# A change to a kernel

A Trainium2 kernel in raw Bass. Each change is traced through the code before it is run; then its result is given, and at the end why.

## The inputs

From the reference program:

~~~python
D_MODEL = 1024
BATCH = 1
SEQ = 128
DEPTH = 1
DEC_BATCH = 1
DEC_SEQ = 128
PAST_LEN = 128
GRID_W = 64
POOL_WIDTH = 512
POOL_GROUPS = 4
POOL_GROUP_DIM = POOL_WIDTH // POOL_GROUPS
POOL_WINDOWS = (2, 4, 8, 16)
RWKV_WIDTH = 512
RWKV_HEAD_SIZE = 64
RWKV_HEADS = RWKV_WIDTH // RWKV_HEAD_SIZE
DECAY_LORA = 64
AAA_LORA = 64
GATE_LORA = 128
N_EXPERTS = 32
TOP_K = 4
D_FF = 1024
SWIGLU_ALPHA = 1.702
SWIGLU_LIMIT = 7.0
RMS_EPS = 1e-6
GN_EPS = 1e-5 * RWKV_HEAD_SIZE
N_MOD = 6
OFF_R = POOL_WIDTH
OFF_MERGE = OFF_R + 3 * RWKV_WIDTH + 2 * DECAY_LORA + 2 * AAA_LORA + GATE_LORA
IN_COLS = OFF_MERGE + 2 * D_MODEL
SHIFT_COLS = OFF_MERGE - OFF_R
kernel_name = "pool_birwkv7_moe_prefix_dit"
~~~

The reference program's inputs, by name, type and shape:

~~~text
x_prompt: float32 [1, 128, 1024]
x_sample: float32 [1, 128, 1024]
state_fwd: float32 [1, 1, 8, 64, 64]
state_bwd: float32 [1, 1, 8, 64, 64]
c: float32 [1, 1024]
c_ctx: float32 [1024]
w_mod: float32 [1, 1024, 6144]
b_mod: float32 [1, 6144]
norm_mix_w: float32 [1, 1024]
w_in: float32 [1, 1024, 4480]
b_merge: float32 [1, 2048]
pool_w: float32 [1, 4, 128, 128]
pool_scale: float32 [1, 512]
w_pool_out: float32 [1, 512, 1024]
shift_mu: float32 [1, 1920]
decay_w0: float32 [1, 2, 512]
decay_w2: float32 [1, 2, 64, 512]
iclr_a0: float32 [1, 2, 512]
iclr_a2: float32 [1, 2, 64, 512]
gate_w2: float32 [1, 128, 512]
k_k: float32 [1, 512]
k_a: float32 [1, 512]
r_k: float32 [1, 8, 64]
ln_x_w: float32 [1, 512]
ln_x_b: float32 [1, 512]
w_rwkv_out: float32 [1, 512, 1024]
w_o: float32 [1, 1024, 1024]
norm_ffn_w: float32 [1, 1024]
router_w: float32 [1, 1024, 32]
router_b: float32 [1, 32]
expert_w_gu: float32 [1, 32, 1024, 2048]
expert_b_gu: float32 [1, 32, 2048]
expert_w_down: float32 [1, 32, 1024, 1024]
expert_b_down: float32 [1, 32, 1024]
norm_final_w: float32 [1024]
~~~

## The kernel

This version passes the check below. Parts that the changes do not touch are left out, as marked.

~~~python
import concourse.bass as bass
from concourse import mybir
from contextlib import ExitStack
F32 = mybir.dt.float32
I32 = mybir.dt.int32
U32 = mybir.dt.uint32
ALU = mybir.AluOpType
ACT = mybir.ActivationFunctionType
AX = mybir.AxisListType
P = 128
D = 1024
T = 128
NS = 2
TT = NS * T
# ... lines 15 to 24 left out
NE = 32
FF = 1024
SLOTS = 64
EXTRA = 16
ITEMS = NE + EXTRA + 1
DECAY = 0.6065306597126334
LIMIT = 7.0
ALPHA = 1.702
RMS_EPS = 1e-6
GN_EPS = 1e-5 * HS
RING = 12
FRING = 8
CW = 2048
# ... lines 38 to 43 stand in the diff
ORDER = [12, 13, 14, 4, 5, 6, 7, 0, 1, 2, 3, 8, 9, 10, 11]
POS = {t: n for n, t in enumerate(ORDER)}
def front_chunks():
    out, at = [], {}
    def add(kind, i, slot):
        if kind == "A":
            out.append(("w_mod", D * (i // MC), D, 2 * (i % MC), slot, ("moda_mm", i + 1)))
        elif kind == "B":
            out.append(("w_mod", D * (2 + i // MC), D, 2 * (i % MC), slot, ("modb_mm", i + 1)))
        elif kind == "R":
# ... lines 54 to 96 left out
def trunk_kernel(nc, A, O, scratch):
    ctx = ExitStack()
    sems = {}
    def S(name):
        if name not in sems:
            sems[name] = ctx.enter_context(nc.semaphore(name))
        return sems[name]
# ... lines 104 to 106 left out
    ident = sb("ident", [P, P])
    ones = sb("ones", [P, P])
    upp = sb("upp", [P, P])
# ... lines 110 to 146 left out
    qr = sb("qr", [P, 2, NS, NT, 2, T])
    bt = sb("bt", [P, 2, NS, NT, T])
    kt_ = sb("kt_", [P, 2, NS, NT, T])
# ... lines 150 to 164 left out
    tri = em[:, 512:512 + 2 * (T + 1)].rearrange("p (d t) -> p d t", d=2)
# ... lines 166 to 207 left out
    bdn = area[:, 512:1024]
    bdg = area[:, 3072:4096].rearrange("p (s n) -> p s n", s=NS)
    gt2 = [spare[:], poolw[:].rearrange("p g t -> p (g t)")]
# ... lines 211 to 219 left out
    act_ = pmT[:].rearrange("p c t -> p (c t)")[:, 0:512]
    actT = pmT[:].rearrange("p c t -> p (c t)")[:, 512:1024].rearrange("p (j h s) -> p j h s", j=4, h=2)
    ysb = [kk[:].rearrange("p c t -> p (c t)")[:, 0:512], raw[:].rearrange("p c t -> p (c t)")[:, 512:1024]]
    combT = kk[:, 3, :].rearrange("p (s t) -> p s t", s=NS)
    pwt = kk[:].rearrange("p c t -> p (c t)")[:, 512:768].rearrange("p (i t) -> p i t", i=NS)
    p2 = vt[:, 0, 0:256].rearrange("p (i s) -> p i s", i=NS)
    pw = vt[:, 0, 256:512].rearrange("p (i s) -> p i s", i=NS)
    sele = vt[:, 1, 0:SLOTS]
# ... lines 228 to 234 left out
    comb = sb("comb", [P, NS, NE])
    tick = sb("tick", [P, 1])
    rank = sb("rank", [P, NS, NE])
    cst = vt[:, 1, SLOTS:SLOTS + NS * NE].rearrange("p (s e) -> p s e", s=NS)
# ... lines 239 to 241 left out
    cnt = sb("cnt", [NE, 8])
    fl = sb("fl", [NE, 3])
    posc = sb("posc", [NE, 3])
    oh16 = sb("oh16", [NE, 3, EXTRA])
    e16 = sb("e16", [NE, 2, EXTRA])
    item = sb("item", [1, ITEMS + 1], I32)
    base = sb("base", [P, ITEMS])
    fstat = sb("fstat", [P, 4])
    banks = [ctx.enter_context(nc.psum_tensor(f"bank{i}", [P, 512], F32)) for i in range(8)]
# ... lines 251 to 263 left out
    AFTER = {n: i + 1 for names in (
        ("prmT", "xnT", "prbT", "pcnt", "gate0", "gate1", "s0", "norm", "inorm", "vt0", "vt1", "rk", "pooled", "mixed"),
        ("grow", "mean", "var", "istd", "shift", "shiftb", "logits", "rank", "pos", "list")) for i, n in enumerate(names)}
    DONE = {n: i + 1 for i, n in enumerate(("shift", "rws", "sqsum", "r2", "sel", "top", "extra", "e16", "comb", "combT", "items"))}
# ... lines 268 to 270 left out
    def _(sp):
# ... lines 272 to 324 left out
        def expert_unit(e, u):
            if u < GU_UNITS:
                src = A["expert_w_gu"][0][bass.ds(e, 1), 2 * P * u:2 * P * (u + 1), :].rearrange("o (p i) n -> p (o i n)", i=2)
            else:
                r = 4 * P * (u - GU_UNITS)
                src = A["expert_w_down"][0][bass.ds(e, 1), r:r + 4 * P, :].rearrange("o (p i) n -> p (o i n)", i=4)
# ... lines 331 to 351 left out
        def expert(it, e):
            for u in range(NU):
                sp.wait_ge(S("chunk_used"), it * NU + (u + 1 - NU))
                expert_unit(e, u)
        with sp.Fori(1, NE - 1) as it:
            expert(it, it)
        sp.wait_ge(S("late_dve"), DONE["items"])
        n_items = sp.value_load(item[0:1, ITEMS:ITEMS + 1], min_val=NE, max_val=NE + EXTRA)
        with sp.Fori(NE - 1, n_items) as it:
            expert(it, sp.value_load(item[0:1, bass.ds(it, 1)], min_val=0, max_val=NE - 1))
# ... lines 362 to 366 left out
    def _(pool):
        g = nc.gpsimd
        n = [0]
        def step(ins):
            n[0] += 1
            ins.then_inc(S("pool_step"), 1)
            pool.wait_ge(S("pool_step"), n[0])
# ... lines 374 to 376 left out
        def keep(dst, src, pattern, op, fill, b=0, cm=1):
            step(g.affine_select(out=dst, in_=src, compare_op=op, fill=fill, base=b, pattern=pattern,
                                 channel_multiplier=cm))
        def build_spread():
            step(g.memset(spread[:], 0.0))
            for q in range(NT):
                ins = g.affine_select(out=spread[:].rearrange("p (h c) -> p h c", h=2), in_=spread[:].rearrange("p (h c) -> p h c", h=2),
                                      compare_op=ALU.not_equal, fill=1.0, base=-32 * q, pattern=[[-1, 2], [0, HS]], channel_multiplier=1)
# ... lines 385 to 387 left out
        step(g.memset(ident[:], 0.0))
        step(g.memset(ones[:], 1.0))
        keep(ident[:], ident[:], [[-1, P]], ALU.not_equal, 1.0)
# ... lines 391 to 394 left out
        keep(upp[:], ones[:], [[1, P]], ALU.is_gt, 0.0, cm=-1)
        keep(mqr[:, 0, 0, :], ones[:], [[1, P]], ALU.is_gt, 0.0, cm=-1)
        keep(mqr[:, 0, 1, :], ones[:], [[1, P]], ALU.is_ge, 0.0, cm=-1)
        keep(mqr[:, 1, 0, :], ones[:], [[-1, P]], ALU.is_gt, 0.0)
        keep(mqr[:, 1, 1, :], ones[:], [[-1, P]], ALU.is_ge, 0.0)
        step(g.memset(rowlo[0:HS, :], 1.0))
        step(g.memset(hsum[:], 0.0))
        for h in range(2):
            r = slice(h * HS, (h + 1) * HS)
# ... lines 404 to 409 left out
        for i, w in enumerate(WINDOWS):
            keep(pband[:, i, :], ones[:], [[-1, P]], ALU.is_ge, 0.0, b=w // 2)
            keep(pband[:, i, :], pband[:, i, :], [[1, P]], ALU.is_gt, 0.0, b=w // 2, cm=-1)
        signal(g.memset(base[:], 1.0), "consts_ready", MASKS)
        build_spread()
        step(g.iota(iotai[:], [[0, 2], [1, SLOTS]], base=0, channel_multiplier=0))
        step(g.tensor_copy(iota2[:], iotai[:]))
        step(g.iota(iotai[:], [[0, P]], base=0, channel_multiplier=1))
        step(g.tensor_copy(eidx[:], iotai[:]))
        step(g.tensor_copy(iota3[:], iota2[:, 0:3]))
        step(g.iota(item[:, 0:NE], [[1, NE]], base=0, channel_multiplier=0))
        step(g.memset(item[:, NE:ITEMS + 1], 0))
        signal(g.tensor_scalar(thr3[:], iota2[:, 0:3], float(SLOTS), float(SLOTS), ALU.mult, ALU.add), "consts_ready", LISTS)
        pool.wait_ge(S("pu_mm"), 2)
        signal(g.memset(ring[:, 0:2, :], 0.0), "yz_ready", 1)
        def bonus(j):
            src = (bt, kt_)[j]
            for d in range(2):
                g.tensor_tensor(bfin[:, d, :, :], src[:, d, 0, :, :], fin[:, d, :].unsqueeze(2).to_broadcast([P, NT, T]),
                                ALU.mult).then_inc(S("bf_ready"), 1)
        pool.wait_ge(S("front_mm"), AFTER["rk"])
# ... lines 431 to 442 left out
        for h in range(2):
            r = slice(h * HS, (h + 1) * HS)
# ... lines 445 to 452 left out
        for h in range(2):
            pool.dma_start(gt2[1][h * SLOTS:(h + 1) * SLOTS, :],
                           scratch[1, 1:2, h * 512:(h + 1) * 512].to_broadcast([SLOTS, 512])).then_inc(S("gt2_in"), 16)
# ... lines 456 to 458 left out
        for h in range(2):
            pool.dma_start(gt2[0][h * SLOTS:(h + 1) * SLOTS, :],
                           scratch[1, 0:1, h * 512:(h + 1) * 512].to_broadcast([SLOTS, 512])).then_inc(S("gt2_in"), 16)
        for r in range(4):
            pool.dma_start(bgu[r * NE:(r + 1) * NE, :], A["expert_b_gu"][0][:, r * 512:(r + 1) * 512]).then_inc(S("bgu_in"), 16)
        for r in range(4):
            pool.dma_start(bdn[r * NE:(r + 1) * NE, :], A["expert_b_down"][0][:, (r // 2) * 512:(r // 2 + 1) * 512]).then_inc(S("bdn_in"), 16)
    @block.tensor
    def _(pe):
        mm = nc.tensor.matmul
        tr = nc.tensor.transpose
        pe.wait_ge(S("consts_ready"), IDENT)
        pe.wait_ge(S("rows_a_in"), 96)
        tr(banks[0][:, 0:96], rows_a[:], ident[0:96, 0:96]).then_inc(S("front_mm"), 1)
        for s in range(NS):
            pe.wait_ge(S("xn_ready"), s + 1)
            for k in range(KT):
                b = banks[1 + k // 2]
                last = tr(b[:, (k % 2) * TT + s * T:(k % 2) * TT + (s + 1) * T], xn[:, s, k * P:(k + 1) * P], ident[:])
# ... lines 478 to 503 left out
        tr(banks[0][:, 128:183], rows_b[:], ident[0:55, 0:55]).then_inc(S("front_mm"), 1)
# ... lines 505 to 527 left out
        mm(banks[5][:, :], ones[:], pband[:].rearrange("p g t -> p (g t)"), start=True, stop=True).then_inc(S("front_mm"), 1)
# ... lines 529 to 544 left out
        def decay_mm():
# ... lines 546 to 548 left out
            for s in range(NS):
                for d in range(2):
                    r = slice(d * HS, (d + 1) * HS)
                    last = mm(banks[4 + 2 * d + s][:, :], pr[r, 12, s * T:(s + 1) * T], w2[d][r, :], start=True, stop=True)
                last.then_inc(S("z_done"), 1)
        def iclr_mm():
            pe.wait_ge(S("mix_done"), POS[13] + 1)
            for j in range(2):
                pe.wait_ge(S("zb_ready"), j + 3)
                for q in (2 * j, 2 * j + 1):
                    for d in range(2):
                        r = slice(d * HS, (d + 1) * HS)
# ... lines 561 to 570 left out
        def state_in_turn():
            pe.wait_ge(S("state_in"), 128)
            pe.wait_ge(S("a_ready"), 3)
            for d in range(2):
                for q in range(NT):
                    i = d * NT + q
                    last = tr(banks[6][:, i * HS:(i + 1) * HS], s0raw[:, d, q, :], ident[0:HS, 0:HS])
            last.then_inc(S("front_mm"), 1)
        def cum(i):
# ... lines 580 to 585 left out
            for q in range(2):
                last = mm(banks[CUM_BANK[i]][:, q * 256:q * 256 + T + 1], sig[:, d, s, (2 * t2 + q) * P:(2 * t2 + q + 1) * P],
# ... lines 588 to 595 left out
        def inorm_mm():
# ... lines 597 to 599 left out
            for q in range(NT):
                r = slice(32 * q, 32 * q + 32)
                last = mm(banks[4 + q][:, 0:TT], spread[r, :], hst[r, :], start=True, stop=True)
            last.then_inc(S("front_mm"), 1)
        def u_mats(s, d):
# ... lines 605 to 608 left out
            for q in range(NT):
                for h in range(2):
                    r = slice(h * HS, (h + 1) * HS)
# ... lines 612 to 614 left out
                    last = mm(banks[U_BANK[n][h]][:, q * T:(q + 1) * T], one, two, start=True, stop=True)
            last.then_inc(S("umat_mm"), 1)
        def vt_turn():
            pe.wait_ge(S("umat_ev"), 8)
            pe.wait_ge(S("mix_done"), RTILES)
            for s in range(NS):
                for q in range(NT):
                    last = tr(banks[6 + s][:, q * P:(q + 1) * P], pr[:, 8 + q, s * T:(s + 1) * T], ident[:])
# ... lines 623 to 629 left out
        def pool_proj(c):
# ... lines 631 to 633 left out
            for s in range(NS):
                for k in range(KT):
                    last = mm(banks[s][:, 256 * c:256 * c + 256], hnT[:, k, s * T:(s + 1) * T], w[:, k, :],
                              start=(k == 0), stop=(k == KT - 1))
            last.then_inc(S("pu_mm"), 1)
        def pool_mm():
            pe.wait_ge(S("utok_ready"), 2)
            pe.wait_ge(S("vt_ready"), 2)
            for gi in range(4):
                for s in range(NS):
                    last = mm(banks[6 + gi // 2][:, (gi % 2) * TT + s * T:(gi % 2) * TT + (s + 1) * T],
# ... lines 645 to 653 left out
        def states_turn(j):
            pe.wait_ge(S("pooled_ready"), 2)
            for d in range(2):
# ... lines 657 to 659 left out
                for q in range(NT):
                    last = tr(banks[6 + d][:, q * P:(q + 1) * P], bfin[:, d, q, :], ident[:])
# ... lines 662 to 731 left out
        def m5(n):
# ... lines 733 to 736 left out
            for q in range(NT):
                for a in range(2):
                    r = slice(a * HS, (a + 1) * HS)
                    last = mm(banks[n % 2][r, q * HS:(q + 1) * HS], Um[r, 4 * n + q, r], Ym[r, 4 * n + q, r], start=True, stop=True)
            last.then_inc(S("m5_mm"), 1)
        def x5(n):
# ... lines 743 to 750 left out
            for q in range(NT):
                for a in range(2):
                    r, c = slice(a * HS, (a + 1) * HS), slice(a * HS + 32, (a + 1) * HS)
# ... lines 754 to 757 left out
        LO, HI = slice(0, HS), slice(HS, P)
# ... lines 759 to 787 left out
        def kq(s, d):
# ... lines 789 to 793 left out
            for q in range(NT):
                for h in range(2):
                    r = slice(h * HS, (h + 1) * HS)
                    last = mm(banks[2 + h][:, q * T:(q + 1) * T], bt[r, d, s, q, :], qr[r, d, s, q, 1, :], start=True, stop=True)
            last.then_inc(S("kq_mm"), 1)
        def kq_state(s, d):
            n = 2 * s + d
            for p in range(2):
# ... lines 802 to 809 left out
                for q in (2 * p, 2 * p + 1):
                    for h in range(2):
                        r = slice(h * HS, (h + 1) * HS)
# ... lines 813 to 815 left out
        def z(s, d):
# ... lines 817 to 826 left out
            for q in range(NT):
# ... lines 828 to 830 left out
                for h in range(2):
                    o = slice((2 * q + h) * HS, (2 * q + h + 1) * HS)
# ... lines 833 to 844 left out
        def y(s):
            pe.wait_ge(S("u_ev"), 2 * s + 2)
            pe.wait_ge(S("kq_ev"), 12 * s + 12)
            for q in range(NT):
                for d in range(2):
                    for h in range(2):
                        o = banks[0][h * HS:(h + 1) * HS, q * T:(q + 1) * T]
                        mm(o, vt[:, s, (2 * q + h) * HS:(2 * q + h + 1) * HS], kqm(s, d)[:, h, q, 1, :], start=(d == 0), stop=False)
                    for h in range(2):
                        o = banks[0][h * HS:(h + 1) * HS, q * T:(q + 1) * T]
                        last = mm(o, us[:, d, q, h, :], qbm(s)[:, d, h, q, :], start=False, stop=(d == 1 and s == 0))
                    if s == 1:
                        for h in range(2):
                            r = slice(h * HS, (h + 1) * HS)
                            last = mm(banks[0][r, q * T:(q + 1) * T], s0p[:, d * NT + q, h, :], qr[:, d, s, q, 1, :], start=False, stop=(d == 1))
# ... lines 860 to 869 left out
        def grow_turn():
            pe.wait_ge(S("gcol_ready"), 1)
            pe.wait_ge(S("bk_ready"), 4)
            tr(banks[6][0:64, 0:P], gcol[:].rearrange("p g s k -> p (g s k)"), ident[:]).then_inc(S("late_mm"), 1)
# ... lines 874 to 908 left out
        last.then_inc(S("late_mm"), 1)
# ... lines 910 to 925 left out
        last.then_inc(S("late_mm"), 1)
# ... lines 927 to 929 left out
        for q in range(NT):
            r = slice(32 * q, 32 * q + 32)
            last = mm(banks[4 + q][:, 0:TT], spread[r, :], hst[r, :], start=True, stop=True)
        last.then_inc(S("late_mm"), 1)
# ... lines 934 to 938 left out
        last.then_inc(S("late_mm"), 1)
        branch("RO", kk, "rout_mm", range(KT))
        pe.wait_ge(S("late_dve"), DONE["shift"])
        mm(banks[7][:, NE:NE + NS * NE], ones[0:NE, :], lg[0:NE, :, :].rearrange("p s e -> p (s e)"), start=True, stop=True).then_inc(S("late_mm"), 1)
        def x1_turn(c):
            for s in range(NS):
                pe.wait_ge(S("wo_used"), 2 * c + s + 1)
                for k in (2 * c, 2 * c + 1):
                    last = tr(banks[XT[2 * (c % 2) + k % 2]][:, s * T:(s + 1) * T], x[:, s, k * P:(k + 1) * P], ident[:])
            last.then_inc(S("x1t_mm"), 1)
        def logits(c):
            pe.wait_ge(S("x1a_ready"), c + 1)
            pe.wait_ge(S("x1d_ready"), c + 1)
            for k in (2 * c, 2 * c + 1):
                for s in range(NS):
                    last = mm(banks[4 + s][:, 0:NE], hnT[:, k, s * T:(s + 1) * T], rws[:, s, k, :], start=(k == 0), stop=(k == KT - 1))
            return last
        def start_sums(j):
            s, h = j // 2, j % 2
            mm(banks[j][:, :], ident[:], x[:, s, h * 512:(h + 1) * 512], start=True, stop=True)
        pe.wait_ge(S("rout_used"), KT)
        for c in range(4):
            arrived(pe, AT["WO", c])
            for s in range(NS):
# ... lines 963 to 965 left out
                for k in range(KT):
                    last = mm(banks[n % 2][:, 0:256], ms[:, k, s * T:(s + 1) * T], ring_in(AT["WO", c])[:, k, :],
# ... lines 968 to 971 left out
            if c == 1:
                pe.wait_ge(S("late_dve"), DONE["rws"])
# ... lines 974 to 976 left out
        logits(3).then_inc(S("late_mm"), 1)
        for j in range(3):
            start_sums(j)
        pe.wait_ge(S("late_dve"), DONE["sel"])
        mm(banks[6][:, 0:2 * NE], upp[:], sel[:].rearrange("p s e -> p (s e)"), start=True, stop=True)
        mm(banks[6][:, NE:2 * NE], ones[:], sel[:, 0, :], start=False, stop=True, skip_group_check=True)
        for s in range(NS):
            last = mm(banks[7][0:NE, 64:65], sel[:, s, :], ones[:, 0:1], start=(s == 0), stop=(s == 1))
        last.then_inc(S("late_mm"), 1)
        def gather(first=False):
            for s in range(NS):
                if first:
                    pe.wait_ge(S("x2_ready"), s + 1)
                for h in range(2):
                    last = mm(banks[6][h * SLOTS:(h + 1) * SLOTS, :], p2[:, s, 0:SLOTS], x2t[:, s, h * 512:(h + 1) * 512],
                              start=(s == 0), stop=(s == NS - 1))
            last.then_inc(S("gathered"), 1)
        def gather_turn():
            for jj in range(2):
                for i in range(2):
# ... lines 997 to 1003 stand in the diff
                last = mm(b[h * SLOTS:(h + 1) * SLOTS, :], sele[q, :], bgu[q, :], start=True, stop=False)
            return last
        pe.wait_ge(S("bgu_in"), 64)
        pe.wait_ge(S("sele_ready"), 1)
        up_bias(L, 2)
        up_bias(G, 0).then_inc(S("sele_used"), 1)
        pe.wait_ge(S("sel_ready"), 1)
        gather(first=True)
        pe.wait_ge(S("late_dve"), DONE["extra"])
        mm(banks[7][0:NE, 65:66], upp[0:NE, 0:NE], cnt[:, 1:2], start=True, stop=True)
        mm(banks[7][:, 66:67], ones[0:NE, :], cnt[:, 1:2], start=True, stop=True).then_inc(S("late_mm"), 1)
        pe.wait_ge(S("xgt_ready"), 1)
        gather_turn()
        start_sums(3)
        def list_mm():
            pe.wait_ge(S("late_dve"), DONE["e16"])
            mm(banks[7][:, 96:96 + EXTRA], eidx[0:NE, :], e16[:, 0, :], start=True, stop=True)
            mm(banks[7][:, 128:128 + EXTRA], ones[0:NE, :], e16[:, 1, :], start=True, stop=True)
            pe.wait_ge(S("late_dve"), DONE["comb"])
            for s in range(NS):
                for h in range(2):
                    last = mm(banks[7][h * SLOTS:h * SLOTS + NE, 256 + s * T:256 + (s + 1) * T], comb[:, s, :], ident[:], start=True, stop=True)
            last.then_inc(S("late_mm"), 1)
        def down_bias():
            pe.wait_ge(S("late_dve"), DONE["combT"])
            for s in range(NS):
                for h in range(2):
                    r = slice(h * SLOTS, h * SLOTS + NE)
                    mm(banks[2 * s + h][:, :], combT[r, s, :], bdg[r, s, :], start=False, stop=True, skip_group_check=True)
        def up_part(u, b, o):
            w = ring[:, 2 * u:2 * u + 2, :]
            for i in range(2):
                for h in range(2):
# ... lines 1037 to 1064 stand in the diff
                pe.wait_ge(S(f"slot{j}_full"), it * 16 + 16 * (FRONT_USES[j] + 1))
# ... lines 1066 to 1088 stand in the diff
        with pe.Fori(NE - 1, n_items) as it:
            expert(it)
    @block.scalar
    def _(act):
        af = nc.scalar.activation
        act.wait_ge(S("x_in"), 32)
        act.wait_ge(S("consts_ready"), IDENT)
        for s in range(NS):
            af(junk[:, s, :], x[:, s, :], ACT.Square, accum_out=stat[:, s:s + 1]).then_inc(S("sq_done"), 1)
        act.wait_ge(S("sq_done"), 2)
# ... lines 1099 to 1101 left out
        for g in range(2):
            act.wait_ge(S("moda_mm"), MC * (g + 1))
            af(mrow_a[:, g, :], banks[MODA_BANK[g]][:, 0:TT], ACT.Copy).then_inc(S("mrow_ready"), 1)
        act.wait_ge(S("front_mm"), AFTER["xnT"])
        act.wait_ge(S("moda_ready"), 1)
        for k in range(4):
            for s in range(NS):
                o = (k % 2) * TT + s * T
                last = af(hnT[:, k, s * T:(s + 1) * T], banks[1 + k // 2][:, o:o + T], ACT.Identity,
                          bias=moda[:, 0, k, s:s + 1], scale=moda[:, 1, k, s:s + 1])
            last.then_inc(S("hna_ready"), 1)
        def raw_out(n):
# ... lines 1114 to 1116 left out
            af(raw[:, n % 4, :], banks[n % 2][:, 0:TT], ACT.Copy).then_inc(S("raw_copied"), 1)
        def b_out(r):
            act.wait_ge(S("modb_mm"), MC * (r + 1))
            af(mrow_b[:, r, :], unit_bank(2 * r), ACT.Copy).then_inc(S("fill_used"), 1)
        def b_turn_out(r):
            act.wait_ge(S("modbt_mm"), r + 1)
            af(modt[:, r, :, :].rearrange("p (j h) s -> p h j s", h=2),
               unit_bank(2 * r + 1).rearrange("p (h j s) -> p h j s", h=2, j=MG)[:, :, :, 0:NS], ACT.Copy).then_inc(S("fill_used"), 1)
# ... lines 1125 to 1139 left out
        def gate_out(j):
            act.wait_ge(S("front_mm"), AFTER["gate0"] + j)
            af(gate[:, 2 * j:2 * j + 2, :].rearrange("p c t -> p (c t)"), banks[4 + j][:, :], ACT.Copy).then_inc(S("gate_ready"), 1)
        def cum_out(i):
# ... lines 1144 to 1147 left out
            excl, incl = ps[:, :, d:d + T], ps[:, :, 1 - d:1 - d + T]
            af(qr[:, d, s, 2 * t2:2 * t2 + 2, 0, :], excl, ACT.Exp, scale=-DECAY)
            af(qr[:, d, s, 2 * t2:2 * t2 + 2, 1, :], incl, ACT.Exp, scale=-DECAY)
            if s == 1:
                af(pms[:, d * NT + 2 * t2:d * NT + 2 * t2 + 2], ps[:, :, d * T], ACT.Exp, scale=DECAY)
# ... lines 1153 to 1169 left out
        act.wait_ge(S("front_mm"), AFTER["s0"])
        af(s0t[:].rearrange("p i v -> p (i v)"), banks[6][:, :], ACT.Copy).then_inc(S("s0_ready"), 1)
# ... lines 1172 to 1184 left out
        act.wait_ge(S("front_mm"), AFTER["norm"])
# ... lines 1186 to 1197 left out
        for s in range(NS):
            af(utok[:, s, :], banks[s][:, :], ACT.Copy).then_inc(S("utok_ready"), 1)
        for s in range(NS):
            act.wait_ge(S("front_mm"), AFTER["vt0"] + s)
            af(vt[:, s, :], banks[6 + s][:, :], ACT.Copy).then_inc(S("vt_ready"), 1)
# ... lines 1203 to 1206 left out
        act.wait_ge(S("front_mm"), AFTER["pooled"])
        for j in range(2):
            af(pooled[:, 2 * j:2 * j + 2, :].rearrange("p g t -> p (g t)"), banks[6 + j][:, :], ACT.Copy).then_inc(S("pooled_ready"), 1)
        merge_out(2)
        merge_out(3)
        def states_out(j):
            act.wait_ge(S("rkk_ready"), 1)
            for d in range(2):
                act.wait_ge(S("bk_done"), 2 * j + d + 1)
                af(bkt[:, j, d, :], banks[6 + d][:, :], ACT.Copy).then_inc(S("bk_ready"), 1)
        states_out(0)
        act.wait_ge(S("front_mm"), AFTER["mixed"])
        for j in range(2):
            for g in (2 * j, 2 * j + 1):
                last = af(pmT[:, g, :], banks[4 + j][:, (g % 2) * TT:(g % 2 + 1) * TT], ACT.Copy, scale=prb[:, 15 + g:16 + g])
# ... lines 1222 to 1227 left out
        def m5_out(n):
            act.wait_ge(S("m5_mm"), n + 1)
            af(mt5[:, n, :, :].rearrange("p q t -> p (q t)"), banks[n % 2][:, 0:TT], ACT.Copy).then_inc(S("m5_ev"), 1)
        def yt5_out(n):
            act.wait_ge(S("x5_mm"), n + 1)
            for a in range(2):
                r, c = slice(a * HS, a * HS + 32), slice(a * HS + 32, (a + 1) * HS)
                last = af(YTm[r, 4 * n:4 * n + 4, c], banks[4 + n % 2][r, 0:TT].rearrange("p (q t) -> p q t", q=NT)[:, :, 32:HS], ACT.Copy, scale=-1.0)
# ... lines 1236 to 1242 left out
        LO, HI = slice(0, HS), slice(HS, P)
        def m6_out(s, d):
            act.wait_ge(S("m6_mm"), 2 * s + d + 1)
            af(mt6[HI, s, d, :, :].rearrange("p i t -> p (i t)"), banks[d][HI, :], ACT.Copy).then_inc(S("m6_ev"), 1)
        def x6_out(s, d):
            act.wait_ge(S("x6_mm"), 2 * s + d + 1)
            ms_ = slice(16 * s + 8 * d, 16 * s + 8 * d + 8)
# ... lines 1250 to 1253 left out
            af(dst, ps.rearrange("p (i t) -> p i t", i=2 * NT), ACT.Copy, scale=-1.0).then_inc(S("x6_ev"), 1)
        def z_out(s, d):
# ... lines 1256 to 1260 left out
            af(zs[:, d, :, :].rearrange("p i v -> p (i v)"), banks[d][:, :], ACT.Copy, scale=-1.0).then_inc(S("z_ev"), 1)
        def u_out(s, d):
# ... lines 1263 to 1268 left out
            af(us[:, d, :, :, :].rearrange("p q h v -> p (q h v)"), banks[d][:, :], ACT.Copy).then_inc(S("u_ev"), 1)
# ... lines 1270 to 1285 left out
        for h in range(2):
            r = slice(h * HS, (h + 1) * HS)
            for dd in range(2):
                last = af(so[r, dd * NT:(dd + 1) * NT, :], banks[2 + dd][r, :].rearrange("p (q k) -> p q k", q=NT)[:, :, r], ACT.Copy)
# ... lines 1290 to 1297 left out
        act.wait_ge(S("late_mm"), AFTER["var"])
        act.wait_ge(S("y_evac"), 2)
        af(hst, banks[5][:, 0:TT], ACT.Sqrt, bias=epsg[:], scale=1.0 / HS).then_inc(S("gstd_ready"), 1)
        def x1_out(c):
            act.wait_ge(S("x1t_mm"), c + 1)
            af(hnT[:, 2 * c, :], banks[XT[2 * (c % 2)]][:, 0:TT], ACT.Copy).then_inc(S("x1a_ready"), 1)
# ... lines 1304 to 1310 left out
        act.wait_ge(S("late_dve"), DONE["sqsum"])
        af(stat[:, 6:8], stat[:, 4:6], ACT.Sqrt, bias=epsr[:], scale=1.0 / D).then_inc(S("rms2_ready"), 1)
        act.wait_ge(S("late_dve"), DONE["top"])
        for s in range(NS):
            last = af(tw[:, s, :], top8[:, s, 0:4], ACT.Exp, bias=fstat[:, s:s + 1])
        last.then_inc(S("exp_ready"), 1)
        def gathered_out(n):
            act.wait_ge(S("gathered"), n)
            af(xgt, banks[6][:, :], ACT.Copy).then_inc(S("xgt_ready"), 1)
        def gather_turn_out(n):
            act.wait_ge(S("xgT_done"), n)
            af(xg.rearrange("p k h s -> p (k h s)"), banks[6][:, :], ACT.Copy).then_inc(S("xg_ready"), 1)
        gathered_out(1)
        gather_turn_out(1)
# ... lines 1325 to 1333 stand in the diff
        act.wait_ge(S("late_dve"), DONE["items"])
        n_items = act.value_load(item[0:1, ITEMS:ITEMS + 1], min_val=NE, max_val=NE + EXTRA)
        with act.Fori(NE - 1, n_items) as it:
            expert(it)
        af(fstat[:, 2:4], stat[:, 6:8], ACT.Sqrt, bias=epsr[:], scale=1.0 / D).then_inc(S("sq_done"), 1)
        for s in range(NS):
            act.wait_ge(S(("scattered_ctx", "scattered_lat")[s]), n_items)
            for h in range(2):
                af(hnT[:, 2 * (2 * s + h):2 * (2 * s + h) + 2, :].rearrange("p k t -> p (k t)"), banks[2 * s + h][:, :], ACT.Square,
                   accum_out=stat[:, 2 * s + h:2 * s + h + 1]).then_inc(S("sq_done"), 1)
# ... lines 1344 to 1349 left out
    def _(dve):
        v = nc.vector
        MUL, ADD, SUB = ALU.mult, ALU.add, ALU.subtract
        n = [0]
        def step(ins):
            n[0] += 1
            ins.then_inc(S("dve_step"), 1)
        def sync():
            dve.wait_ge(S("dve_step"), n[0])
        def own(ins):
            step(ins)
            sync()
        def last_of(name, count):
            dve.wait_ge(S(name), count)
# ... lines 1364 to 1367 left out
        dve.wait_ge(S("front_mm"), AFTER["prmT"])
# ... lines 1369 to 1373 left out
        last_of("prm_ready", 1)
        dve.wait_ge(S("csig_ready"), 1)
        v.tensor_tensor(cpad[:, :, 0:NS].rearrange("p k s -> p s k"), prm[:, 0:16].rearrange("p (s k) -> p s k", s=NS), csig[:], MUL).then_inc(S("cpad_ready"), 1)
        own(v.reduce_sum(par4[:], ident[:].rearrange("p (n j) -> p j n", j=4), axis=AX.X))
        own(v.tensor_tensor(par2[:], par4[:, 0:2], par4[:, 2:4], ADD))
        own(v.reduce_sum(quad[:], ident[:].rearrange("p (n j) -> p j n", j=NE), axis=AX.X))
        dve.wait_ge(S("front_mm"), AFTER["prbT"])
        own(v.tensor_copy(prb[:], banks[0][:, 128:183]))
        m15 = prb[:, 0:RTILES]
        step(v.tensor_scalar(mu[:, 0, :], m15, -1.0, 1.0, MUL, ADD))
# ... lines 1384 to 1387 left out
        v.tensor_scalar(kam[:], prb[:, 31:35], -1.0, 1.0, MUL, ADD).then_inc(S("prb_ready"), 1)
        dve.wait_ge(S("modat_mm"), 2)
        for g in range(2):
            step(v.tensor_tensor(moda[:, g, :, :].rearrange("p (j h) s -> p h j s", h=2),
                                 banks[6][:, g * MW:(g + 1) * MW].rearrange("p (h j s) -> p h j s", h=2, j=MG)[:, :, :, 0:NS],
                                 prm[:, 16 + KT * g:16 + KT * (g + 1)].rearrange("p (j h) -> p h j", h=2).unsqueeze(3).to_broadcast([P, 2, MG, NS]), ADD))
        sync()
        v.scalar_tensor_tensor(moda[:, 1, :, :], moda[:, 1, :, :], 1.0, col(prm[:, 64:72], NS), ADD, MUL).then_inc(S("moda_ready"), 1)
        last_of("moda_ready", 1)
        dve.wait_ge(S("front_mm"), AFTER["xnT"])
        for k in range(4, KT):
            for s in range(NS):
                o = (k % 2) * TT + s * T
                last = v.tensor_scalar(hnT[:, k, s * T:(s + 1) * T], banks[1 + k // 2][:, o:o + T], moda[:, 1, k, s:s + 1],
                                       moda[:, 0, k, s:s + 1], MUL, ADD)
            last.then_inc(S("hnd_ready"), 1)
        dve.wait_ge(S("consts_ready"), MASKS)
        step(v.tensor_scalar(tri[:, 0, 0:T], mqr[:, 0, 0, :], rowlo[:], None, SUB))
        step(v.tensor_scalar(tri[:, 0, T:T + 1], ones[:, 0:1], rowlo[:], None, SUB))
        step(v.tensor_scalar(tri[:, 1, T:T + 1], rowlo[:], -1.0, None, ADD))
        v.tensor_scalar(tri[:, 1, 0:T], mqr[:, 1, 1, :], rowlo[:], -1.0, ADD, ADD).then_inc(S("tri_ready"), 1)
        dve.wait_ge(S("front_mm"), AFTER["pcnt"])
# ... lines 1410 to 1413 left out
        v.tensor_tensor(pband[:], pband[:], bc(ident[:], 4), SUB).then_inc(S("pband_ready"), 1)
        last_of("prb_ready", 1)
        sync()
        def mix(n):
# ... lines 1418 to 1422 left out
            def add(dst, src, j):
                return v.scalar_tensor_tensor(dst, src, mu[:, j, ct:ct + 1], dst, MUL, ADD)
            og, rg = o_[:, T:TT].rearrange("p (r c) -> p r c", c=GRID_W), r_[:, T:TT].rearrange("p (r c) -> p r c", c=GRID_W)
            step(add(o_[:, 1:T], r_[:, 0:T - 1], 1))
            own(add(og[:, :, 1:], rg[:, :, :-1], 3))
            step(add(o_[:, 0:T - 1], r_[:, 1:T], 2))
# ... lines 1429 to 1431 left out
        def scan_ops(s):
            ts = slice(s * T, (s + 1) * T)
# ... lines 1434 to 1443 left out
            last_of("scan_ops_ready", s + 1)
        for t in range(3):
            mix(t)
        for i in range(4):
            dve.wait_ge(S("z_done"), i % 2 + 1)
            v.tensor_tensor(sig[:, i // 2, i % 2, :], banks[4 + i][:, :], w0row[:, i // 2, :], ADD).then_inc(S("zb_ready"), 1)
        for t in range(3, 7):
            mix(t)
        last_of("mix_done", 7)
# ... lines 1453 to 1458 left out
        for d in range(2):
            for q in range(NT):
                step(v.tensor_scalar(kd[:, d, q, :], aa[:, d, q, :], prb[:, 31 + q:32 + q], kam[:, q:q + 1], MUL, ADD))
# ... lines 1462 to 1469 left out
        dve.wait_ge(S("front_mm"), AFTER["inorm"])
# ... lines 1471 to 1476 left out
        last_of("mix_done", 11)
        last_of("kk_ready", 1)
        dve.wait_ge(S("cum_used"), 6)
        step(v.tensor_copy(fin[:, 0, :], qr[:, 0, 0, :, 1, T - 1]))
# ... lines 1481 to 1487 left out
        v.tensor_copy(tick[:], ones[:, 0:1]).then_inc(S("fin_ready"), 1)
        for t in range(12, 15):
            mix(t)
        last_of("mix_done", RTILES)
        for i in range(4):
            dve.wait_ge(S("umat_mm"), i + 1)
            dve.wait_ge(S("cum_done"), 8)
            for h in range(2):
                v.tensor_tensor(Um[:, 8 * i + 4 * h:8 * i + 4 * h + 4, :], banks[U_BANK[i][h]][:].rearrange("p (i t) -> p i t", i=4),
                                bc(upp[:], 4), MUL).then_inc(S("umat_ev"), 1)
        sync()
        own(v.tensor_tensor(raw[:], kd[:, 0, :, :], kd[:, 1, :, :], ADD))
# ... lines 1500 to 1503 left out
        last_of("umat_ev", 8)
        for b in range(4):
            r = slice(32 * b, 32 * b + 32)
# ... lines 1507 to 1509 left out
        dve.wait_ge(S("front_mm"), AFTER["rk"])
# ... lines 1511 to 1526 left out
        for b in range(4):
            r = slice(32 * b, 32 * b + 32)
# ... lines 1529 to 1533 left out
        for b in range(4):
            r = slice(32 * b, 32 * b + 32)
# ... lines 1536 to 1540 left out
        own(v.tensor_tensor(modb[:].rearrange("p g k s -> p (g k) s"), modt[:].rearrange("p g k s -> p (g k) s"),
                            col(prm[:, 32:64], NS), ADD))
        step(v.scalar_tensor_tensor(modb[:, 2, :, :], modb[:, 2, :, :], 1.0, col(prm[:, 72:80], NS), ADD, MUL))
# ... lines 1544 to 1549 left out
        last_of("leaf_ready", 2)
        def y5_out(n):
            dve.wait_ge(S("x5_mm"), n + 1)
            for a in range(2):
                r, c = slice(a * HS + 32, (a + 1) * HS), slice(a * HS, a * HS + 32)
# ... lines 1555 to 1572 left out
        def y_out(s):
            dve.wait_ge(S("y_mm"), s + 1)
            v.tensor_tensor(kk[:, :, s * T:(s + 1) * T], banks[0][:].rearrange("p (q t) -> p q t", q=NT),
                            corr[:, :, s * T:(s + 1) * T], ADD).then_inc(S("y_evac"), 1)
        y5_out(0)
        y5_out(1)
        dve.wait_ge(S("late_mm"), AFTER["grow"])
# ... lines 1580 to 1594 left out
        last_of("y_evac", 2)
        dve.wait_ge(S("late_mm"), AFTER["mean"])
# ... lines 1597 to 1609 left out
        dve.wait_ge(S("late_mm"), AFTER["istd"])
# ... lines 1611 to 1613 left out
        for q in range(NT):
            step(v.tensor_scalar(kk[:, q, :], kk[:, q, :], prb[:, 39 + q:40 + q], prb[:, 43 + q:44 + q], MUL, ADD))
# ... lines 1616 to 1619 left out
        dve.wait_ge(S("late_mm"), AFTER["shift"])
        own(v.tensor_scalar(cnt[:, 4:4 + NS], banks[7][0:NE, 0:NS], rtb[:, 0:1], None, ADD))
        for s in range(NS):
            last = v.tensor_scalar(lg[0:NE, s, :], ident[0:NE, 0:NE], cnt[:, 4 + s:5 + s], None, MUL)
            if s == 0:
                step(last)
        last.then_inc(S("late_dve"), 1)
# ... lines 1627 to 1630 left out
        last.then_inc(S("late_dve"), 1)
        last_of("yn_ready", 1)
        last_of("pout_used", KT)
        for m in range(KT):
            dve.wait_ge(S("rout_mm"), m + 1)
            own(v.tensor_tensor(gate[:, m % 4, :], merge[:, KT + m, :], banks[m % 4][:, 0:TT], MUL))
            v.tensor_tensor(ms[:, m, :], ms[:, m, :], gate[:, m % 4, :], ADD).then_inc(S("rout_used"), 1)
        dve.wait_ge(S("late_mm"), AFTER["shiftb"])
# ... lines 1639 to 1642 left out
        def expert_row(e):
            v.tensor_copy(sele, quad[:, bass.ds(e, 1)].to_broadcast([P, SLOTS])).then_inc(S("sele_ready"), 1)
        expert_row(0)
        dve.wait_ge(S("gbc_in"), 32)
        for c in range(4):
            for s in range(NS):
                i = 2 * c + s
                dve.wait_ge(S("wo_mm"), i + 1)
                cs = slice(256 * c, 256 * c + 256)
                own(v.tensor_tensor(corr[:, i % 4, :], banks[i % 2][:, 0:256], gbc[:, s, cs], MUL))
                v.tensor_tensor(x[:, s, cs], x[:, s, cs], corr[:, i % 4, :], ADD).then_inc(S("wo_used"), 1)
# ... lines 1654 to 1657 left out
            if c < 3:
                last_of("wo_used", 2 * c + 2)
# ... lines 1660 to 1663 left out
        v.reduce_sum(stat[:, 4:6], sqp, axis=AX.X).then_inc(S("late_dve"), 1)
        last_of("wo_used", 8)
# ... lines 1666 to 1669 left out
        v.reciprocal(stat[:, 4:6], stat[:, 6:8]).then_inc(S("late_dve"), 1)
        last_of("late_dve", DONE["r2"])
        def choose(n, e):
            for s in range(NS):
                last = v.tensor_scalar(p2[:, s, :], iota2[:], base[:, bass.ds(n, 1)], rank[:, s, bass.ds(e, 1)], ADD, ALU.is_equal)
            last.then_inc(S("sel_ready"), 1)
        dve.wait_ge(S("late_mm"), AFTER["logits"])
        for s in range(NS):
            step(v.scalar_tensor_tensor(lg[:, s, :], banks[4 + s][:, 0:NE], stat[:, 4 + s:5 + s], cst[:, s, :], MUL, ADD))
# ... lines 1679 to 1691 left out
        v.reduce_sum(sel[:], oh4.rearrange("p s j e -> p s e j"), axis=AX.X).then_inc(S("late_dve"), 1)
        last_of("late_dve", DONE["sel"])
        v.scalar_tensor_tensor(x2t[:, 0, :], x2t[:, 0, :], stat[:, 4:5], shift2[0], MUL, ADD).then_inc(S("x2_ready"), 1)
        dve.wait_ge(S("late_mm"), AFTER["rank"])
        own(v.scalar_tensor_tensor(rank[:], banks[6][:, 0:2 * NE].rearrange("p (s e) -> p s e", s=NS), 1.0, sel[:], ADD, MUL))
        choose(0, 0)
        v.scalar_tensor_tensor(x2t[:, 1, :], x2t[:, 1, :], stat[:, 5:6], shift2[1], MUL, ADD).then_inc(S("x2_ready"), 1)
        v.tensor_scalar(fstat[:, 0:2], top8[:, :, 0], -1.0, None, MUL).then_inc(S("late_dve"), 1)
        own(v.tensor_copy(cnt[:, 0:1], banks[7][0:NE, 64:65]))
        own(v.tensor_scalar(fl[:], thr3[0:NE, :], cnt[:, 0:1], None, ALU.is_lt))
        v.reduce_sum(cnt[:, 1:2], fl[:], axis=AX.X).then_inc(S("late_dve"), 1)
        dve.wait_ge(S("late_mm"), AFTER["pos"])
        own(v.tensor_copy(cnt[:, 2:3], banks[7][0:NE, 65:66]))
        own(v.tensor_scalar(posc[:], iota3[0:NE, :], cnt[:, 2:3], None, ADD))
        for c in range(3):
            own(v.tensor_scalar(oh16[:, c, :], iota2[0:NE, 0:EXTRA], posc[:, c:c + 1], fl[:, c:c + 1], ALU.is_equal, MUL))
        step(v.tensor_tensor(e16[:, 0, :], oh16[:, 0, :], oh16[:, 1, :], ADD))
        own(v.scalar_tensor_tensor(e16[:, 1, :], oh16[:, 1, :], 2.0, oh16[:, 0, :], MUL, ADD))
        step(v.tensor_tensor(e16[:, 0, :], e16[:, 0, :], oh16[:, 2, :], ADD))
        own(v.scalar_tensor_tensor(e16[:, 1, :], oh16[:, 2, :], 3.0, e16[:, 1, :], MUL, ADD))
        v.tensor_scalar(e16[:, 1, :], e16[:, 1, :], float(SLOTS), None, MUL).then_inc(S("late_dve"), 1)
        dve.wait_ge(S("exp_ready"), 1)
        own(v.reduce_sum(fstat[:, 2:4], tw[:], axis=AX.X))
        own(v.reciprocal(fstat[:, 2:4], fstat[:, 2:4]))
        own(v.tensor_tensor(twn[:], tw[:], fstat[:, 2:4].unsqueeze(2).to_broadcast([P, NS, 4]), MUL))
# ... lines 1717 to 1741 stand in the diff
            last.then_inc(S("pw_ready"), 1)
            dve.wait_ge(S("pw_ready"), it + 1)
            dve.wait_ge(S("gathered"), it + 1)
            choose(it + 1, nxt)
            dve.wait_ge(S("g_mm"), it + 1)
            v.tensor_scalar(gsb, banks[4][:, :], LIMIT, None, ALU.min).then_inc(S("g_ready"), 1)
            dve.wait_ge(S("g_ready"), it + 1)
            dve.wait_ge(S("sg_ready"), it + 1)
            v.tensor_tensor(sgb, gsb, sgb, MUL).then_inc(S("gl_done"), 1)
            dve.wait_ge(S("chunk_used"), it * NU + GU_UNITS)
            v.tensor_scalar(lcb, banks[5][:, :], LIMIT, -LIMIT, ALU.min, ALU.max).then_inc(S("lin_done"), 1)
            dve.wait_ge(S("lin_done"), it + 1)
# ... lines 1754 to 1765 stand in the diff
            v.tensor_tensor(fstat[:, s:s + 1], stat[:, 2 * s:2 * s + 1], stat[:, 2 * s + 1:2 * s + 2], ADD).then_inc(S("sum_ready"), 1)
            dve.wait_ge(S("rms3_ready"), s + 1)
            own(v.reciprocal(fstat[:, 2 + s:3 + s], fstat[:, 2 + s:3 + s]))
            for h in range(2):
                cs = slice(512 * h, 512 * h + 512)
                v.scalar_tensor_tensor(x[:, s, cs], banks[2 * s + h][:, :], fstat[:, 2 + s:3 + s], wfin[h], MUL, MUL).then_inc(S("out_ready"), 1)
    return ctx
_INS = ['x_prompt', 'x_sample', 'state_fwd', 'state_bwd', 'c', 'c_ctx', 'w_mod', 'b_mod', 'norm_mix_w', 'w_in', 'b_merge',
        'pool_w', 'pool_scale', 'w_pool_out', 'shift_mu', 'decay_w0', 'decay_w2', 'iclr_a0', 'iclr_a2', 'gate_w2',
        'k_k', 'k_a', 'r_k', 'ln_x_w', 'ln_x_b', 'w_rwkv_out', 'w_o', 'norm_ffn_w', 'router_w', 'router_b',
# ... lines 1776 to 1793 left out
~~~

## The check

Each version is built for the chip and then run in the instruction-level simulator with its race detector on. The run must end, and the outputs must be finite and agree with the reference within bounds. A version can fail by a data race, a semaphore race, a deadlock, NaN or inf, wrong values, a read of memory that it has not written, or a refusal by the build. The simulator fills memory that was never written with NaN and refuses most reads of bytes that still belong to an earlier tile.

## Change 1, to the kernel above

~~~diff
--- before.py
+++ after.py
@@ -38,6 +38,7 @@
 GU_UNITS = 4
 DN_UNITS = 2
 NU = GU_UNITS + DN_UNITS
+MIDDLE = 20
 MC = 4
 MG = 4
 MW = D // MG
@@ -997,7 +998,7 @@
                     c = 2 * jj + i
                     last = tr(banks[6][:, c * P:(c + 1) * P], xgt[:, 2 * P * jj + i:2 * P * (jj + 1):2], ident[:])
             last.then_inc(S("xgT_done"), 1)
-        G, L = banks[4], banks[5]
+        G, L, DN = banks[4], banks[5], banks[7]
         def up_bias(b, r):
             for h in range(2):
                 q = slice((r + h) * NE, (r + h + 1) * NE)
@@ -1037,28 +1038,28 @@
                     last = mm(b[h * SLOTS:(h + 1) * SLOTS, :], xg[:, 2 * (u % 2) + i, u // 2, :], w[:, i, o + h * 512:o + (h + 1) * 512],
                               start=False, stop=(u == GU_UNITS - 1 and i == 1))
             return last
-        def expert(it, first=False):
+        def expert(it):
             pe.wait_ge(S("xg_ready"), it + 1)
             for u in range(GU_UNITS):
                 pe.wait_ge(S(f"slot{2 * u}_full"), it * 16 + 16 * (FRONT_USES[2 * u] + 1))
                 last = up_part(u, G, 0)
                 if u < 2:
                     up_part(u, L, FF).then_inc(S("chunk_used"), 1)
-                    if first:
-                        (list_mm, down_bias)[u]()
             last.then_inc(S("g_mm"), 1)
             for u in range(2, GU_UNITS):
                 up_part(u, L, FF).then_inc(S("chunk_used"), 1)
+            pe.wait_ge(S("sel_ready"), it + 2)
+            gather()
+            pe.wait_ge(S("act_ready"), it + 1)
+            for i in range(4):
+                last = tr(G[:, i * P:(i + 1) * P], act_[:, i::4], ident[:])
+            last.then_inc(S("actT_done"), 1)
             pe.wait_ge(S("pw_ready"), it + 1)
             for s in range(NS):
-                last = tr(banks[7][:, s * T:(s + 1) * T], pw[:, s, :], ident[:])
+                last = tr(L[:, s * T:(s + 1) * T], pw[:, s, :], ident[:])
             last.then_inc(S("pwt_done"), 1)
-            pe.wait_ge(S("act_ready"), it + 1)
-            for i in range(4):
-                last = tr(L[:, i * P:(i + 1) * P], act_[:, i::4], ident[:])
-            last.then_inc(S("actT_done"), 1)
-            pe.wait_ge(S("sel_ready"), it + 2)
-            gather()
+            pe.wait_ge(S("xgt_ready"), it + 2)
+            gather_turn()
             pe.wait_ge(S("actT_ready"), it + 1)
             for u in range(DN_UNITS):
                 j = 2 * (GU_UNITS + u)
@@ -1066,23 +1067,24 @@
                 w = ring[:, j:j + 2, :].rearrange("p g (i n) -> p (g i) n", i=2)
                 for i in range(4):
                     for h in range(2):
-                        last = mm(G[h * SLOTS:(h + 1) * SLOTS, :], actT[:, i, u, :], w[:, i, h * 512:(h + 1) * 512],
+                        last = mm(DN[h * SLOTS:(h + 1) * SLOTS, :], actT[:, i, u, :], w[:, i, h * 512:(h + 1) * 512],
                                   start=(u == 0 and i == 0), stop=(u == DN_UNITS - 1 and i == 3))
                 last.then_inc(S("chunk_used"), 1)
-            pe.wait_ge(S("xgt_ready"), it + 2)
-            gather_turn()
             pe.wait_ge(S("pwt_ready"), it + 1)
+            pe.wait_ge(S("sele_ready"), it + 2)
+            up_bias(L, 2)
+            up_bias(G, 0).then_inc(S("sele_used"), 1)
             for s in range(NS):
                 pe.wait_ge(S("ysb_ready"), it * NS + (s + 1))
                 for h in range(2):
                     r = slice(h * SLOTS, (h + 1) * SLOTS)
                     last = mm(banks[2 * s + h][:, :], pwt[r, s, :], ysb[s][r, :], start=False, stop=True, skip_group_check=True)
                 last.then_inc(S(("scattered_ctx", "scattered_lat")[s]), 1)
-            pe.wait_ge(S("sele_ready"), it + 2)
-            up_bias(L, 2)
-            up_bias(G, 0).then_inc(S("sele_used"), 1)
-        expert(0, first=True)
-        with pe.Fori(1, NE - 1) as it:
+        with pe.Fori(0, MIDDLE) as it:
+            expert(it)
+        list_mm()
+        down_bias()
+        with pe.Fori(MIDDLE, NE - 1) as it:
             expert(it)
         pe.wait_ge(S("late_dve"), DONE["items"])
         n_items = pe.value_load(item[0:1, ITEMS:ITEMS + 1], min_val=NE, max_val=NE + EXTRA)
@@ -1325,9 +1327,9 @@
         def expert(it):
             act.wait_ge(S("g_ready"), it + 1)
             af(sgb, gsb, ACT.Sigmoid, scale=ALPHA).then_inc(S("sg_ready"), 1)
+            gathered_out(it + 2)
             act.wait_ge(S("pwt_done"), it + 1)
-            af(pwt.rearrange("p s t -> p (s t)"), banks[7][:, 0:TT], ACT.Copy).then_inc(S("pwt_ready"), 1)
-            gathered_out(it + 2)
+            af(pwt.rearrange("p s t -> p (s t)"), banks[5][:, 0:TT], ACT.Copy).then_inc(S("pwt_ready"), 1)
             gather_turn_out(it + 2)
         with act.Fori(0, NE - 1) as it:
             expert(it)
@@ -1717,25 +1719,7 @@
         own(v.tensor_tensor(cw4, oh4, over_choices(twn[:]), MUL))
         v.reduce_sum(comb[:], cw4.rearrange("p s j e -> p s e j"), axis=AX.X).then_inc(S("late_dve"), 1)
         dve.wait_ge(S("gt2_in"), 64)
-        dve.wait_ge(S("bdn_in"), 64)
-        last_of("x2_ready", 1)
-        for s in range(NS):
-            step(v.tensor_tensor(bdg[:, s, :], bdn, gt2[s], MUL))
-        dve.wait_ge(S("late_mm"), AFTER["list"])
-        for h in range(2):
-            r = slice(h * SLOTS, h * SLOTS + NE)
-            step(v.tensor_copy(combT[r, :, :].rearrange("p s t -> p (s t)"), banks[7][r, 256:512]))
-        sync()
-        v.tensor_copy(tick[:], ones[:, 0:1]).then_inc(S("late_dve"), 1)
-        step(v.tensor_copy(item[0:1, NE:NE + EXTRA], banks[7][0:1, 96:96 + EXTRA]))
-        step(v.tensor_scalar(base[:, NE:NE + EXTRA], banks[7][:, 128:128 + EXTRA], 1.0, None, ADD))
-        own(v.tensor_scalar(item[0:1, ITEMS:ITEMS + 1], banks[7][0:1, 66:67], float(NE), None, ADD))
-        v.tensor_copy(tick[:], ones[:, 0:1]).then_inc(S("late_dve"), 1)
-        dve.wait_ge(S("late_dve"), DONE["items"])
-        n_items = dve.value_load(item[0:1, ITEMS:ITEMS + 1], min_val=NE, max_val=NE + EXTRA)
-        with dve.Fori(0, n_items) as it:
-            e = dve.value_load(item[0:1, bass.ds(it, 1)], min_val=0, max_val=NE - 1)
-            nxt = dve.value_load(item[0:1, bass.ds(it + 1, 1)], min_val=0, max_val=NE - 1)
+        def expert(it, e, nxt):
             dve.wait_ge(S("sel_ready"), it + 1)
             for s in range(NS):
                 last = v.tensor_scalar(pw[:, s, :], p2[:, s, :], comb[:, s, bass.ds(e, 1)], None, MUL)
@@ -1754,12 +1738,36 @@
             dve.wait_ge(S("gl_done"), it + 1)
             v.scalar_tensor_tensor(act_, lcb, 1.0, sgb, ADD, MUL).then_inc(S("act_ready"), 1)
             dve.wait_ge(S("actT_done"), it + 1)
-            v.tensor_copy(actT.rearrange("p j h s -> p (j h s)"), banks[5][:, :]).then_inc(S("actT_ready"), 1)
+            v.tensor_copy(actT.rearrange("p j h s -> p (j h s)"), banks[4][:, :]).then_inc(S("actT_ready"), 1)
             dve.wait_ge(S("sele_used"), it + 1)
             expert_row(nxt)
             dve.wait_ge(S("chunk_used"), it * NU + NU)
-            v.tensor_tensor(ysb[0], banks[4][:, :], gt2[0], MUL).then_inc(S("ysb_ready"), 1)
-            v.tensor_tensor(ysb[1], banks[4][:, :], gt2[1], MUL).then_inc(S("ysb_ready"), 1)
+            v.tensor_tensor(ysb[0], banks[7][:, :], gt2[0], MUL).then_inc(S("ysb_ready"), 1)
+            v.tensor_tensor(ysb[1], banks[7][:, :], gt2[1], MUL).then_inc(S("ysb_ready"), 1)
+        with dve.Fori(0, MIDDLE) as it:
+            expert(it, it, it + 1)
+        dve.wait_ge(S("bdn_in"), 64)
+        last_of("x2_ready", 1)
+        for s in range(NS):
+            step(v.tensor_tensor(bdg[:, s, :], bdn, gt2[s], MUL))
+        dve.wait_ge(S("late_mm"), AFTER["list"])
+        for h in range(2):
+            r = slice(h * SLOTS, h * SLOTS + NE)
+            step(v.tensor_copy(combT[r, :, :].rearrange("p s t -> p (s t)"), banks[7][r, 256:512]))
+        sync()
+        v.tensor_copy(tick[:], ones[:, 0:1]).then_inc(S("late_dve"), 1)
+        step(v.tensor_copy(item[0:1, NE:NE + EXTRA], banks[7][0:1, 96:96 + EXTRA]))
+        step(v.tensor_scalar(base[:, NE:NE + EXTRA], banks[7][:, 128:128 + EXTRA], 1.0, None, ADD))
+        own(v.tensor_scalar(item[0:1, ITEMS:ITEMS + 1], banks[7][0:1, 66:67], float(NE), None, ADD))
+        v.tensor_copy(tick[:], ones[:, 0:1]).then_inc(S("late_dve"), 1)
+        with dve.Fori(MIDDLE, NE - 1) as it:
+            expert(it, it, it + 1)
+        dve.wait_ge(S("late_dve"), DONE["items"])
+        n_items = dve.value_load(item[0:1, ITEMS:ITEMS + 1], min_val=NE, max_val=NE + EXTRA)
+        with dve.Fori(NE - 1, n_items) as it:
+            e = dve.value_load(item[0:1, bass.ds(it, 1)], min_val=0, max_val=NE - 1)
+            nxt = dve.value_load(item[0:1, bass.ds(it + 1, 1)], min_val=0, max_val=NE - 1)
+            expert(it, e, nxt)
         dve.wait_ge(S("wfin_in"), 32)
         for s in range(NS):
             dve.wait_ge(S("sq_done"), 13 + 2 * s)
~~~

### Trace

1. Hunks in order.
 - `MIDDLE = 20` is added.
 - PE: `DN = banks[7]` is added.
 - PE `expert`: the `first` argument goes. `gather()` moves up, the act transposes go to G (bank 4), the pw transposes to L (bank 5), `gather_turn()` moves ahead of the down product, the down product goes to bank 7, and the bias products move ahead of the scatter.
 - PE loops: 0 to 20, then `list_mm(); down_bias()`, then 20 to 31, then the tail.
 - ACT: `gathered_out` precedes the pwt copy, which reads bank 5.
 - DVE: the `bdg`/`combT`/`item` block moves from before the loop to between two loops of `expert`. actT is read from bank 4 and ysb from bank 7.

2. Banks 4 and 5 in trip 0. Can the act transposes overwrite G before DVE has read it? `pe.wait_ge(S("act_ready"), 1)` follows DVE's `gsb` read (g_ready) and `lcb` read (lin_done), and DVE waits on both counts before `act_`. The pw transposes into bank 5 follow the same PE wait, so L has been read too. Trip 19 has act_ready 20 and the same chain. Closed.

3. Can `up_bias(L, 2)` and `up_bias(G, 0)` overwrite transposes that are still being copied? `pwt_ready` >= it+1 comes first and covers ACT's bank 5 read; `actT_ready` >= it+1 precedes the down product and covers DVE's bank 4 read. `sele_ready` >= it+2 needs DVE's `expert_row(nxt)`, which waits for sele_used >= it+1. In trip 0 the preamble's `up_bias(G, 0)` gave sele_used 1, and `expert_row(0)` gave sele_ready 1, so the second arrives. No cycle.

4. Bank 6 and the new ACT order.
 - ACT runs sigmoid, `gathered_out(it+2)`, the pwt copy, `gather_turn_out(it+2)`.
 - PE runs gather (gathered it+2), act transposes, pw transposes (pwt_done it+1), wait for xgt_ready it+2, then gather_turn.
 - PE's gather needs sel_ready it+2 from DVE's `choose(it+1, nxt)`, which waits only for pw_ready and gathered it+1, both available. The gather overwrites bank 6 after xg_ready it+1, so that read is over.
 - `xg` is rewritten after xgT_done. The Trainium skill's TensorE page says matmuls complete in program order, so the up products that read xg are finished by then.
 Orders agree at trips 0, 19 and 30.

5. Bank 7 as DN, between trips. The next down product needs the ysb reads finished. PE waits for ysb_ready >= 2*it+2 before its second scatter, so both DVE reads of bank 7 are done before the next trip and, after trip 19 (ysb_ready 40), before `list_mm()`. The products that follow in trip 20 wait for actT_ready 21, which DVE raises after the list block ending in `own(...)`. Closed as a race.

6. Semaphore values of the moved block. late_dve: e16 is 8, comb is 9, and DVE raises both before its first loop. PE's list_mm passes, late_mm reaches list (10), DVE copies combT and raises 10, PE's down_bias passes, DVE raises 11 for items. SP and ACT need items only after trip 30. PE's first 20 trips use no list output. No hang here. Trips 0 to 30 take e = it, matching the iota in `item[:, 0:NE]`; nxt at trip 30 is 31.

7. Contents of bank 7 that the moved block reads. It reads columns 256:512, 96:112, 128:144 and column 66. The first three are written by `list_mm()` immediately before. Who writes column 66? Only the preamble: `mm(banks[7][:, 66:67], ones[0:NE, :], cnt[:, 1:2], ...)`, the total count of extra blocks. DVE copies column 65 into `cnt[:, 2:3]` early, but column 66 is read only by `item[0:1, ITEMS:ITEMS + 1], banks[7][0:1, 66:67], float(NE)`.

8. Does anything touch column 66 in between? Formerly that read came before DVE's loop, hence before pw_ready 1 and before any bank 7 transposes. Now 20 trips run first. Each executes `mm(DN[h * SLOTS:(h + 1) * SLOTS, :], ...)` with start=True at u=0, i=0, over all 512 columns, both halves, so partition 0 column 66 is overwritten in trip 0 and every trip through 19. The Trainium skill's PSUM page states that a first matmul overwrites its destination. `list_mm` does not rewrite column 66; its ranges are 96:112, 128:144, 256:512. Its start clears bits only, not that word.

9. What DVE obtains: row 0, column 66 of expert 19's down product, plus 32.0, converted to int32. The bytes are written and ordered, so neither a NaN nor a race follows. Without down bias that product is a float of ordinary activation size, so the sum lands close to 32. Every engine loads the same `item[ITEMS]`, so SP, PE, ACT and DVE agree on the trip count, and ACT's scattered waits use it too: no hang while the value stays in range.

10. Effect on results. If the sum becomes 32, `Fori(31, 32)` runs expert 31 and no extra block, so tokens of any expert above 64 rows lose that expert's output. If it becomes 33, only one extra trip runs. The answer survives only when the converted number happens to equal 32 plus the true count. The true count is sums of `fl` over thresholds 64, 128 and 192; with 256 tokens and four choices the average load is 32. Whether an expert passes 64 depends on drawn inputs that are not printed; shared modulation shifts enter the router logits through `cst`, which makes uneven loads plausible.

11. Could DVE's bdn or bdg be overwritten during the 20 trips? The definitions of gsb, sgb and lcb are left out, so no verdict rests on them. combT is kk flat 768:1024, clear of ysb[0] (0:512) and pwt (512:768). gt2_in 64 still precedes the first ysb.

12. Weighing. The bank rotation, the waits and the loop split hold. The lost count in column 66 is certain on every schedule; it gives a finite, ordered, wrong trip count. Its visible consequence is missing extra blocks, hence finite outputs away from the reference. A pass would need a converted number that happens to equal 32 plus the true count; an out-of-range trip count is a lesser possibility. The forecast is wrong values.

Verdict before the run: it gives wrong values (chance of passing: 10 in 100).

### Result

The version failed with a data race.

~~~text
RaceCondition: Single-core race (core 0)
READ(comb) without proper synchronization with prior op WRITE(comb) which is DVE instruction #435, but this READ is only synchronized with DVE instructions through #434.
Prior Instruction I-3671 : DVE TensorReduce wait:S[dve_step]>=298 out=[dt.float32@comb_set:[[64, 128], [1, 64]]] in=[dt.float32@gate_set+768:[[1024, 128], [128, 2], [1, 32], [32, 4]]] op=AluOpType.add axis=AxisListType.X  update:S[late_dve]++1
Current Instruction I-3681 : DVE TensorScalarPtr out=[dt.float32@vt_set+256:[[1024, 128], [1, 128]]] in=[dt.float32@vt_set:[[1024, 128], [1, 128]], dt.float32@comb_set:R[DVE_tmp_3684][[64, 128], [1, 1]]] op0=AluOpType.mult reverse0=False op1=AluOpType.bypass reverse1=False apply_transpose=False is_tensor_scalar_addr=False is_scalar_tensor_tensor=False is_tensor_tensor_scan=False negate_second_output=False 
~~~

## Trying a fix

The message names DVE's `reduce_sum` into `comb`, #435 (update of `late_dve`), and the first trip's `pw` product, which reads `comb[:, s, bass.ds(e, 1)]`; the read is synchronized only through #434. Before the change, `dve.wait_ge(S("late_dve"), DONE["items"])` preceded the DVE loop and covered the ninth increment, which belongs to `comb`. The change moved that wait behind both `Fori(0, MIDDLE)` and `Fori(MIDDLE, NE - 1)`, leaving only `gt2_in` and `sel_ready` in front of the read. A repair must wait for `DONE["comb"]` before the first loop; the increment already exists. The same move caused the lost count of steps 7 to 9: column 66 of bank 7 must be read before trip 0 overwrites it. Its `own` also completed the `base` and `item` writes; in the patch an `own` on `base` takes its place.

~~~diff
--- before.py
+++ after.py
@@ -1720,4 +1720,6 @@
         v.reduce_sum(comb[:], cw4.rearrange("p s j e -> p s e j"), axis=AX.X).then_inc(S("late_dve"), 1)
         dve.wait_ge(S("gt2_in"), 64)
+        last_of("late_dve", DONE["comb"])
+        own(v.tensor_scalar(item[0:1, ITEMS:ITEMS + 1], banks[7][0:1, 66:67], float(NE), None, ADD))
         def expert(it, e, nxt):
             dve.wait_ge(S("sel_ready"), it + 1)
@@ -1758,6 +1760,5 @@
         v.tensor_copy(tick[:], ones[:, 0:1]).then_inc(S("late_dve"), 1)
         step(v.tensor_copy(item[0:1, NE:NE + EXTRA], banks[7][0:1, 96:96 + EXTRA]))
-        step(v.tensor_scalar(base[:, NE:NE + EXTRA], banks[7][:, 128:128 + EXTRA], 1.0, None, ADD))
-        own(v.tensor_scalar(item[0:1, ITEMS:ITEMS + 1], banks[7][0:1, 66:67], float(NE), None, ADD))
+        own(v.tensor_scalar(base[:, NE:NE + EXTRA], banks[7][:, 128:128 + EXTRA], 1.0, None, ADD))
         v.tensor_copy(tick[:], ones[:, 0:1]).then_inc(S("late_dve"), 1)
         with dve.Fori(MIDDLE, NE - 1) as it:
~~~

DVE itself raises `late_dve` to 9 before the new wait, so no cycle arises. The count is read after `AFTER["pos"]`, and `own` finishes it before `actT_ready` 1 admits the first down product. `DONE["items"]` still follows all the list writes. The main remaining risk is an overlap of `bdn` with `gsb`, `sgb` or `lcb`, whose definitions are left out: `bdn` must now survive 20 trips. A pass is likelier than not. Chance of passing: 73 in 100.

The patched version passed the check.

The run confirms that the race is gone; the patched version was not run on a chip. The patch cures the fault: `last_of` waits on the write's own completion. "A repair must wait for `DONE["comb"]`" is too strict: the message counts DVE instructions in order, so a wait on the completion of a later one covers the write too. The `own` of the early count read is such a wait, and the run does not separate the two. "must be read before trip 0 overwrites it" is too strong: `list_mm()` could write column 66 after the loop instead. The bank rotation and split loops stay; the count read leaves the moved block.

## Why change 1 failed

A write and a later read of the same bytes on the VectorE queue need a wait that covers the write's completion, or an explicit drain between them. The message applies that rule, and the Trainium skill's VectorE page agrees: a `tensor_reduce` result used as the next op's per-partition scalar was read stale in every trial. The read is the next DVE datapath operation after the write, so a chip can read `comb` stale.

The trace in hindsight. Step 6 went wrong. It says late_dve "comb is 9, and DVE raises both before its first loop" and uses that only to show that PE is not blocked. Issuing the reduce before the loop does not mean it has completed; no step asked which wait orders the loop's own read of `comb`. Step 1 did not list the items wait as removed from before the loop, nor the `sync()` in the moved block. Step 12 is false where it says "The bank rotation, the waits and the loop split hold", and the forecast of wrong values therefore missed the race.

Steps 7 and 8 found a second fault that the code supports. The failing run stopped earlier, so its effect is not run. The patched version lacks it, because DVE reads the count before the first 20 trips. Steps 9 and 10 estimate values that no run shows.

To carry over. When a block with waits is moved behind a loop, list every buffer that loop reads and find a wait that covers each write's completion and still precedes the read, including writes by the same VectorE queue.
